# A change to a kernel

A Trainium2 kernel in raw Bass. Each change is traced through the code before it is run; then its result is given, and at the end why.

## The inputs

From the reference program:

~~~python
D_MODEL = 1024
BATCH = 1
SEQ = 256
DEPTH = 4
CTX_LEN = 256
GRID_W = 64
N_MIXERS = 3
EPS = 1e-6
NA_HEADS = 16
NA_HEAD_DIM = D_MODEL // NA_HEADS
NA_KH = 8
NA_KW = 16
NA_SCALE = NA_HEAD_DIM ** -0.5
RET_HEADS = 4
RET_QK_DIM = D_MODEL // RET_HEADS
RET_V_DIM = 2 * D_MODEL // RET_HEADS
RET_CHUNK = 128
ROPE_BASE = 10000.0
CONV_WIDTH = 31
FFN_HIDDEN = 2816
FFN_CONV_WIDTH = 3
N_NA_LAYERS = (DEPTH + 2) // 3
N_RET_LAYERS = (DEPTH + 1) // 3
N_CONV_LAYERS = DEPTH // 3
kernel_name = 'hybrid_na_retnet_conformer_dit'
F32 = jnp.float32
_drawn_inputs = setup_inputs
def setup_inputs(seed: int = 0) -> dict:
    key = jax.random.key(seed)
    ks = iter(jax.random.split(key, 48))
    D = D_MODEL
    def nrm(shape, scale):
        return jax.random.normal(next(ks), shape, F32) * scale
    base_logit = jnp.log(jnp.power(2.0, 5.0 + jnp.arange(RET_HEADS, dtype=F32)) - 1.0)
    return {
        'x': nrm((BATCH, SEQ, D), 1.0),
        'c': nrm((BATCH, D), 1.0),
        'ctx': nrm((BATCH, CTX_LEN, D), 1.0),
        'c_ctx': nrm((D,), 1.0),
        'ada_w': nrm((DEPTH, D, 6 * D), D ** -0.5),
        'ada_b': nrm((DEPTH, 6 * D), 0.02),
        'norm_mix': 1.0 + nrm((DEPTH, D), 0.1),
        'norm_ffn': 1.0 + nrm((DEPTH, D), 0.1),
        'na_w_qkv': nrm((N_NA_LAYERS, D, 3 * D), D ** -0.5),
        'na_w_o': nrm((N_NA_LAYERS, D, D), D ** -0.5),
        'na_q_gain': 1.0 + nrm((N_NA_LAYERS, NA_HEAD_DIM), 0.1),
        'na_k_gain': 1.0 + nrm((N_NA_LAYERS, NA_HEAD_DIM), 0.1),
        'na_rpb': nrm((N_NA_LAYERS, NA_HEADS, 2 * NA_KH - 1, 2 * NA_KW - 1), 0.1),
        'ret_w_q': nrm((N_RET_LAYERS, D, RET_HEADS * RET_QK_DIM), D ** -0.5),
        'ret_w_k': nrm((N_RET_LAYERS, D, RET_HEADS * RET_QK_DIM), D ** -0.5),
        'ret_w_v': nrm((N_RET_LAYERS, D, RET_HEADS * RET_V_DIM), D ** -0.5),
        'ret_w_g': nrm((N_RET_LAYERS, D, RET_HEADS * RET_V_DIM), D ** -0.5),
        'ret_w_o': nrm((N_RET_LAYERS, RET_HEADS * RET_V_DIM, D), (RET_HEADS * RET_V_DIM) ** -0.5),
        'ret_gn_gain': 1.0 + nrm((N_RET_LAYERS, RET_HEADS * RET_V_DIM), 0.1),
        'ret_decay_logit': base_logit + nrm((N_RET_LAYERS, 2, RET_HEADS), 0.1),
        'cv_w_pw1': nrm((N_CONV_LAYERS, D, 2 * D), D ** -0.5),
        'cv_b_pw1': nrm((N_CONV_LAYERS, 2 * D), 0.02),
        'cv_w_dw': nrm((N_CONV_LAYERS, CONV_WIDTH, D), CONV_WIDTH ** -0.5),
        'cv_b_dw': nrm((N_CONV_LAYERS, D), 0.02),
        'cv_ln_g': 1.0 + nrm((N_CONV_LAYERS, D), 0.1),
        'cv_ln_b': nrm((N_CONV_LAYERS, D), 0.02),
        'cv_w_pw2': nrm((N_CONV_LAYERS, D, D), D ** -0.5),
        'cv_b_pw2': nrm((N_CONV_LAYERS, D), 0.02),
        'ffn_w_up': nrm((DEPTH, D, 2 * FFN_HIDDEN), D ** -0.5),
        'ffn_w_dw': nrm((DEPTH, FFN_CONV_WIDTH, FFN_HIDDEN), FFN_CONV_WIDTH ** -0.5),
        'ffn_b_dw': nrm((DEPTH, FFN_HIDDEN), 0.02),
        'ffn_w_down': nrm((DEPTH, FFN_HIDDEN, D), FFN_HIDDEN ** -0.5),
    }
def setup_inputs(seed=0):
    import zlib
    import numpy as np
    out = dict(_drawn_inputs(seed))
    spreads = {}
    factors = {'na_q_gain': 4.091,
     'na_k_gain': 4.361,
     'na_rpb': 8.0,
     'cv_b_pw1': 8.0,
     'cv_b_dw': 8.0,
     'cv_ln_b': 8.0,
     'cv_b_pw2': 6.909,
     'ffn_b_dw': 3.375}
    for name, (base, spread) in spreads.items():
        noise = np.random.default_rng([zlib.crc32(name.encode()), seed]).standard_normal(out[name].shape)
        drawn = base * np.exp(spread * noise) if base else spread * noise
        out[name] = __import__('jax').numpy.asarray(drawn.astype(out[name].dtype))
    for name, factor in factors.items():
        out[name] = (out[name] * factor).astype(out[name].dtype)
    return out
~~~

## The kernel

This version passes the check below. Parts that the changes do not touch are left out, as marked.

~~~python
from contextlib import ExitStack
import numpy as np
import concourse.bass as bass
from concourse import mybir
F32 = mybir.dt.float32
F32R = mybir.dt.float32r
ALU = mybir.AluOpType
ACT = mybir.ActivationFunctionType
AX = mybir.AxisListType.X
P = 128
D = 1024
C = D // P
CTX = 256
SEQ = 256
T = CTX + SEQ
# ... lines 16 to 25 left out
NA_KW = 16
# ... lines 27 to 30 left out
RET_QK = D // RET_HEADS
RET_V = 2 * D // RET_HEADS
# ... lines 33 to 40 stand in the diff
FFN_H = 2816
FC = FFN_H // P
DOWN = (8, 8, 6)
SLOTS = 4
LEAD = 3
GROUP = 8 * P
# ... lines 47 to 50 left out
ADA_QK = 4
ADA_FIRST = ADA_START + ADA_QK
QUAD = P // 4
COND_SLOTS = 3
# ... lines 55 to 64 left out
class Step:
    def __init__(self, first, per=0, i=0):
        self.first, self.per, self.i = first, per, i
        self.slot = first % SLOTS
        self.n = first + per * i
        self.lap = first // SLOTS + (per // SLOTS) * i
    def ahead(self, k):
        return Step(self.first + k, self.per, self.i)
# ... lines 73 to 75 left out
    for layer in range(DEPTH):
        p = {"mix": group, "mix_tile": tile, "mix_ready": ready}
# ... lines 78 to 112 left out
        self.last = layer == DEPTH - 1
# ... lines 114 to 136 left out
def peeled(engine, count):
    yield 0, True
    if count > 1:
# ... lines 140 to 146 stand in the diff
        def sb(name, shape, dt=F32):
            return ctx.enter_context(nc.sbuf_tensor(name, shape, dt))
        def sem(name):
            return ctx.enter_context(nc.semaphore(name))
        X = sb("X", [P, C, T])
        Hhi = sb("Hhi", [P, C, T], F32R)
        Hlo = sb("Hlo", [P, C, T], F32R)
        Whi = sb("Whi", [P, SLOTS, GROUP], F32R)
        with nc.sbuf_tensor("raw", [P, SLOTS, GROUP], F32) as raw:
            pass
        Wlo = sb("Wlo", [P, SLOTS, GROUP], F32R)
        with nc.sbuf_tensor("scores_lo", [P, 6, T], F32R) as scores_lo:
# ... lines 159 to 167 left out
        scale = sb("scale", [P, 2, C, 2])
# ... lines 169 to 178 left out
        cvf = csilu[:, :, :].rearrange("p c r -> p (c r)")[:, 0:C * CONV_W].rearrange("p (c w) -> p c w", w=CONV_W)
        fff = sb("fff", [P, DEPTH, FC, 4])
        one = sb("one", [P, P])
        one_head = sb("one_head", [P, P])
        ident = sb("ident", [P, P])
# ... lines 184 to 192 left out
        def region(*tensors):
            with ExitStack() as stack:
                return [stack.enter_context(nc.sbuf_tensor(n, s, dt)) for n, s, dt in tensors]
# ... lines 196 to 220 left out
        Ahi_all, Vhi, Vlo = region(("Ahi", [P, 2 * C, T], F32R), ("Vhi", [P, TB, 2 * D], F32R),
                                   ("Vlo", [P, TB, 2 * D], F32R))
        OT, = region(("OT", [P, RET_VC, T], F32))
        Yhi, Ylo = region(("Yhi", [P, RET_VC, T], F32R), ("Ylo", [P, RET_VC, T], F32R))
        _, rope_t = region(("ret_skip", [P, 2 * C * T + 2 * TB * 2 * D], F32), ("rope_t", [P, 4, SEQ], F32))
        A = [[hb[:, 0, :], square[:, 0, :], square[:, 1, :]], [hb[:, 1, :], root[:, :], total[:, :]]]
        Ahi = [[Ahi_all[:, j, :] for j in (2 * h, 2 * h + 1, C + 2 * h)] for h in range(RET_HEADS)]
# ... lines 228 to 239 stand in the diff
        ada_used = sem("ada_used")
        v_made = sem("v_made")
# ... lines 242 to 248 left out
        raw_loaded = [sem(f"raw_loaded{s}") for s in range(SLOTS)]
# ... lines 250 to 254 left out
        weights_used = sem("weights_used")
        tile_free = sem("tile_free")
# ... lines 257 to 314 left out
        gate_silu = sem("gate_silu")
        y_made = sem("y_made")
# ... lines 317 to 326 stand in the diff
        pool_begun = sem("pool_begun")
        product_made = sem("product_made")
        pool_added = sem("pool_added")
        conv_done = sem("conv_done")
# ... lines 331 to 348 left out
        LN_SQUARES = [total[:, :], square[:, 0, :], square[:, 1, :], hb[:, 0, :],
                      root[:, :], hb[:, 1, :], square[:, 0, :], square[:, 1, :]]
# ... lines 351 to 358 stand in the diff
            return 1 + 2 * (C - 1) + 2 * (HALVED[r] == 2) if r else 0
        def sum_first(r):
# ... lines 361 to 396 left out
        def _(sp):
            for src, dst in FIRST_CONSTS:
                full = dst[tuple(slice(None) for _ in dst.shape)]
                sp.dma_start(full, src).then_inc(first_loaded, 16)
            for nth, piece in enumerate(FIRST_SLICES):
                if nth == 2:
                    for s in range(SLOTS):
                        sp.dma_start(raw[:, s, :], weights[s, :, :]).then_inc(raw_loaded[s], 16)
                for q in range(4 * piece, 4 * piece + 4):
                    sp.dma_start(ada_raw[:, q, :], ada[q, :, :]).then_inc(first_ada[q], 16)
            def load_ada(n):
                if n:
                    sp.wait_ge(ada_used, n)
                for q in range(4):
                    sp.dma_start(ada_ring[:, q, :], ada[4 * (ADA_START + n) + q, :, :]).then_inc(ada_loaded[q], 16)
            def refill(first, laps):
                with sp.Fori(0, laps) as i:
                    for s in range(SLOTS):
# ... lines 415 to 427 stand in the diff
            last = layers[-1]
            sp.wait_ge(tile_free, FREE0 + last["down_tile"] + C)
            sp.dma_start(out, X[:, :, XT]).then_inc(out_stored, 16)
            sp.wait_ge(out_stored, 16)
        @block.gpsimd
        def _(pool):
# ... lines 434 to 437 left out
            def add_square(r, nth, c, tok):
                g.tensor_tensor(square[:, c % 2, tok], X[:, c, tok], X[:, c, tok], ALU.mult).then_inc(sum_step, 1)
                pool.wait_ge(sum_step, sum_first(r) + 2 + 2 * nth)
                g.tensor_tensor(total[:, tok], total[:, tok], square[:, c % 2, tok], ALU.add).then_inc(sum_step, 1)
            def scale_weights(n, per=0, i=0):
                pool.wait_ge(cond_weighed, weighed(n) + per * i)
                w = cond_w[:, n % COND_SLOTS, :]
                g.tensor_tensor(w, w, cond[:, 0, :], ALU.mult).then_inc(cond_scaled, 1)
            def after_residual(r, tile0, tok):
                clear_total(r, tok)
                whole = C - 1 - (HALVED[r] == 2)
                for c in range(whole):
                    pool.wait_ge(tile_free, FREE0 + tile0 + 1 + c)
                    add_square(r, c, c, tok)
                if whole == C - 2:
                    pool.wait_ge(ctx_added, ctx_first(r) + 1)
                    add_square(r, whole, whole, CT)
                    pool.wait_ge(tile_free, FREE0 + tile0 + 1 + whole)
                    add_square(r, whole + 1, whole, XT)
            def pairs_staged(layer):
# ... lines 458 to 462 left out
                for half in range(2):
                    if half:
                        pool.wait_ge(rel_ready, 2 * j + 1)
                    for par in range(2):
                        for a in range(6):
                            at = (j * NA_HEADS + some * half) * RPB_H * RPB_W + (a + 5 - par) * RPB_W - 48
                            src = bass.AP(rpb.tensor, at, [[1, GRID_W], [RPB_H * RPB_W, some], [1, GRID_W]])
                            dst = rel_in[:, :, :].rearrange("p (h a) k -> p h a k", a=6)
                            g.dma_start(dst[64 * par:64 * par + 64, :, a, :], src).then_inc(rel_loaded, 16)
# ... lines 472 to 484 left out
                for n, (i, par, b) in enumerate(h.units):
                    if b < 2:
                        pool.wait_ge(inverted, h.u0 // 2 + n // 2 + 1)
                        g.tensor_scalar(prob[n % 6][:, CT], prob[n % 6][:, CT], rinv[:, n // 2 % 4, par:par + 1], None,
                                        ALU.mult).then_inc(narrow_scaled, 1)
# ... lines 490 to 498 left out
            for layer, p in enumerate(layers):
# ... lines 500 to 502 left out
                    out_tile = p["mix_tile"] + 24
                elif layer % 3 == 1:
                    def add(dst, a0, b0):
                        return g.tensor_tensor(dst, decay_t[:, 0, a0:a0 + CTX], decay_t[:, 1, b0:b0 + CTX], ALU.add)
                    for h in range(RET_HEADS):
# ... lines 508 to 513 left out
                        for b, (left, right) in enumerate((((P, 3 * P), (3 * P, P)), ((0, 2 * P), (2 * P, 0)),
# ... lines 515 to 517 left out
                            add(A[h % 2][b][:, CT], *left).then_inc(mask_made, 1)
                            add(A[h % 2][b][:, XT], *right).then_inc(mask_made, 1)
                    pool.wait_ge(ret_out, 3 * RET_HEADS)
# ... lines 521 to 529 stand in the diff
                            pool.wait_ge(product_made, i + 1)
                            if n == 0:
                                pool.wait_ge(pool_begun, c + 1)
                            else:
                                pool.wait_ge(pool_added, i)
                            g.tensor_tensor(pooled[:, c % 2, :], pooled[:, c % 2, :], products[:, i % PRODUCTS, :],
# ... lines 536 to 542 left out
                    out_tile = p["mix_tile"] + 16
# ... lines 544 to 551 left out
        def _(pe):
# ... lines 553 to 564 left out
            def tile(index, static, groups, hi, lo, tok, ready=None):
                pe.wait_ge(tile_free, index + 1)
                dst, k, count = bank[static % 4], 0, sum(n for _, n in groups)
                for st, n in groups:
                    pe.wait_ge(lo_split, st.n + 1)
                    for q in range(n):
                        if ready:
                            pe.wait_ge(ready[0], ready[1] + k + 1)
                        last = three(dst[:, tok], st, slice(P * q, P * q + P), hi[:, k, tok], lo[:, k, tok],
                                     k == 0, k == count - 1)
                        k += 1
                    last.then_inc(weights_used, 1)
            def two_tiles(index, steps, tok, ready):
                pe.wait_ge(tile_free, index + 2)
                pe.wait_ge(lo_split, steps[1].n + 1)
                for k in range(C):
                    pe.wait_ge(h_ready, ready + k + 1)
                    for m in range(2):
                        last = three(bank[m][:, tok], steps[m], slice(P * k, P * k + P), Hhi[:, k, tok],
                                     Hlo[:, k, tok], k == 0, k == C - 1)
                        if k == C - 1:
                            last.then_inc(weights_used, 1)
            def three_tiles(index, steps, ready, r):
# ... lines 588 to 592 left out
                pe.wait_ge(tile_free, index + 2)
                pe.wait_ge(lo_split, steps[1].n + 1)
# ... lines 595 to 614 left out
            def last_halves(index, tiles, groups, hi, lo, r):
# ... lines 616 to 625 left out
                done = 0
                for m in tiles:
                    k = 0
                    for st, n in groups[m]:
                        for q in range(n):
# ... lines 631 to 636 left out
                            k, done = k + 1, done + 1
# ... lines 638 to 689 left out
                pe.wait_ge(tile_free, p["mix_tile"] + 4)
# ... lines 691 to 727 left out
            def na(layer, p):
# ... lines 729 to 735 left out
                for nth, tok in ((0, ALL), (1, XT if last_layer else ALL)):
                    for i, first in ((0, True), (1, False)) if layer == 0 else peeled(pe, 2):
                        steps = [Step(p["mix"] + 8 * nth + m, 4, i) for m in range(4)]
# ... lines 739 to 749 left out
                            three_tiles(p["mix_tile"], steps[:3], p["mix_ready"], 2 * layer)
# ... lines 751 to 753 left out
                                tile(p["mix_tile"] + k, m, [(steps[m], C)], Hhi, Hlo, tok)
# ... lines 755 to 806 left out
                        pe.wait_ge(tile_free, FREE0 + p["mix_tile"] + 2 * C + TB)
                    if s == 1:
                        pe.wait_ge(tile_free, FREE0 + p["mix_tile"] + 2 * C + 2 * TB)
# ... lines 810 to 823 left out
                    tile(p["mix_tile"] + 24 + m, m, groups[m], Hhi, Hlo, tok)
                if not last_layer:
                    last_halves(p["mix_tile"] + 28, (2, 3), groups[4:], Hhi, Hlo, 1)
            def retention(p):
                for i, first in peeled(pe, 4):
                    if first:
                        three_tiles(p["mix_tile"], [Step(p["mix"] + m) for m in range(3)], p["mix_ready"], 2)
                    for m in range(3 if first else 0, 4):
                        tile(p["mix_tile"] + m + 4 * i, m, [(Step(p["mix"] + m, 4, i), C)], Hhi, Hlo, ALL)
                tokens_major(p["v"], 4, p["mix_tile"] + 16)
                pe.wait_ge(rope_step, 17)
                def scores(h):
                    for kb in range(TB):
                        if h and kb < 3:
                            pe.wait_ge(weighted, 3 * (h - 1) + kb + 1)
                        elif h == 0 and kb in (0, 2):
                            pe.wait_ge(tile_free, FREE0 + p["mix_tile"] + (28 if kb == 0 else 29))
                        dst = bank[kb][:, :] if kb < 2 else bank[2][:, CTX * (kb - 2):CTX * (kb - 1)]
# ... lines 842 to 846 left out
                def mix_values(h):
                    for kb in range(TB):
                        pe.wait_ge(score_lo, 3 * h + min(kb, 2) + 1)
                        for b in range(0 if kb < 2 else 2, TB):
                            if h and kb == 0:
                                pe.wait_ge(gn_done, TB * (h - 1) + b + 1)
                            if h == 0 and kb == 0 and b == 0:
                                pe.wait_ge(tile_free, FREE0 + p["mix_tile"] + 32)
                            at = P * b if kb < 2 else CTX * (kb - 2) + P * (b - 2)
                            hi, lo = (a[min(kb, 2)][:, at:at + P] for a in (Ahi[h], Alo[h % 2]))
# ... lines 857 to 870 left out
                            tile(p["mix_tile"] + 32 + m, m, [(Step(p["g"] + m), C)], Hhi, Hlo, ALL)
                    mix_values(h)
                tile(p["mix_tile"] + 34, 2, [(Step(p["g"] + 2), C)], Hhi, Hlo, ALL)
# ... lines 874 to 882 left out
                        tile(p["mix_tile"] + 32 + m + 4 * i, m, [(Step(p["g"] + m, 4, i), C)], Hhi, Hlo, ALL)
                groups = [[(Step(p["o"] + 2 * m), 8), (Step(p["o"] + 2 * m + 1), 8)] for m in range(C)]
                for m in range(C - 1):
                    tile(p["mix_tile"] + 48 + m, m, groups[m], Yhi, Ylo, ALL,
                         (tile_free, FREE0 + p["mix_tile"] + 32) if m == 0 else None)
                last_halves(p["mix_tile"] + 52, (3,), groups[4:], Yhi, Ylo, 3)
            def conv(p):
                def gated(c):
                    steps = [Step(p["mix"] + 2 * c + m) for m in range(2)]
                    if c == 0:
                        three_tiles(p["mix_tile"], steps + [steps[1].ahead(1)], p["mix_ready"], 4)
                    else:
                        for m in range(1 if c == 1 else 0, 2):
                            tile(p["mix_tile"] + 2 * c + m, 2 * c + m, [(steps[m], C)], Hhi, Hlo, ALL)
# ... lines 897 to 912 stand in the diff
                        for i in range(n_added * C - PE_ADDS, n_added * C):
                            pe.wait_ge(product_made, i + 1)
                            last = t.matmul(bank[6 + k][:, :], ident[:, :], products[:, i % PRODUCTS, :],
                                            start=False, stop=i == n_added * C - 1)
                    last.then_inc(conv_done, 1)
# ... lines 918 to 923 left out
                for c in range(C):
                    if c + 1 < C:
                        gated(c + 1)
# ... lines 927 to 939 stand in the diff
                    for b in range(TB):
# ... lines 941 to 950 stand in the diff
                        two_tiles(p["mix_tile"] + 16, [Step(p["o"] + m) for m in range(2)], ALL, p["o_ready"])
                    for m in range(2 if first else 0, 4 if first else 2):
                        tile(p["mix_tile"] + 16 + m + 4 * i, m, groups[m if first else 4 + m], Hhi, Hlo, ALL)
                last_halves(p["mix_tile"] + 20, (2, 3), groups[4:], Hhi, Hlo, 5)
            def ffn(layer, p):
# ... lines 956 to 963 left out
                for i, first in peeled(pe, FC // 2):
                    steps = [Step(p["up"] + m, 4, i) for m in range(4)]
# ... lines 966 to 1004 left out
        def _(act):
            a = nc.scalar
            def split_group(st):
                act.wait_ge(raw_loaded[st.slot], 16 * (st.lap + 1))
                a.activation(Whi[:, st.slot, :], raw[:, st.slot, :], ACT.Copy).then_inc(hi_split, 1)
            def split(st):
                st = st.ahead(LEAD)
                if not isinstance(st.n, int) or st.n < n_groups:
                    split_group(st)
# ... lines 1014 to 1065 left out
            def na(layer, p):
# ... lines 1067 to 1122 left out
                def exponentials(n):
# ... lines 1124 to 1128 left out
                    a.activation(prob[n % 6][:, keys], bank[n % 4][:, keys], ACT.Exp, bias=peak[:, n % 4:n % 4 + 1],
                                 scale=1.0 if b < 2 else -1.0, accum_out=psum_p[:, n // 2 % 4, par:par + 1]).then_inc(exped, 1)
# ... lines 1131 to 1154 left out
            def retention(p):
                act.wait_ge(weights_used, p["mix"])
                act.dma_start(cos_sin[:, :, :], rope).then_inc(cos_loaded, 16)
                act.dma_start(cvf, cv_filter).then_inc(cos_loaded, 16)
                act.wait_ge(lg_step, 2)
                a.activation(small[:, 1, :], small[:, 0, :], ACT.Exp, scale=-1.0).then_inc(lg_step, 1)
# ... lines 1161 to 1165 left out
                for i in bodies(act, 2):
                    for y in range(2):
                        for quarter in range(4):
                            split(Step(p["v"] + 4 * y + quarter, 8, i))
                        act.wait_ge(weights_used, Step(p["v"] + 4 * y + 3, 8, i).n + 1)
# ... lines 1171 to 1174 left out
                def decays(h):
                    act.wait_ge(dist_loaded, 16 * (h + 1))
                    for way in range(2):
                        lg = log_gamma[:, RET_HEADS * way + h:RET_HEADS * way + h + 1]
                        a.activation(decay_t[:, way, :], decay_t[:, way, :], ACT.Exp, scale=lg).then_inc(decayed, 1)
                def high_scores(h):
                    act.wait_ge(ret_scored, 3 * h + 3)
                    for b in range(3):
                        act.wait_ge(weighted, 3 * h + b + 1)
                        a.activation(Ahi[h][b], A[h % 2][b], ACT.Copy).then_inc(score_hi, 1)
# ... lines 1185 to 1197 left out
                for c in range(RET_VC):
                    act.wait_ge(gn_turned, c + 1)
                    a.activation(OT[:, c, :], bank[4 + c % 4][:, :], ACT.Copy).then_inc(ot_copied, 1)
                a.preload_act_table(ACT.Silu)
                for i, first in peeled(act, 4):
                    for m in range(4):
                        st = Step(p["g"] + m, 4, i)
                        act.wait_ge(weights_used, st.n + 1)
# ... lines 1206 to 1209 left out
                        a.activation(Yhi[:, m + 4 * i, :], ring[m], ACT.Copy).then_inc(y_hi, 1)
                a.preload_act_table(ACT.Sqrt)
# ... lines 1212 to 1230 stand in the diff
                    act.wait_ge(weights_used, steps[1].n + 1)
                    a.activation(glu_s[:, k, :], bank[2 * k + 1][:, :], ACT.Sigmoid,
                                 bias=cvb[:, 1, c:c + 1]).then_inc(glu_sigmoid, 1)
                    if c == 0:
# ... lines 1235 to 1251 stand in the diff
                        if n == 0:
                            if c >= 2:
                                act.wait_ge(taps_summed, c - 1)
                            a.activation(pooled[:, k, :].rearrange("p (s n) -> p s n", s=2), window, ACT.Copy, scale=w)\
                                .then_inc(pool_begun, 1)
                            continue
                        i = n_added * c + n - 1
                        if i >= PRODUCTS:
# ... lines 1260 to 1267 stand in the diff
                    if c >= 6:
                        act.wait_ge(ln_added, c - 5)
                    a.activation(LN_SQUARES[c], Wc[:, c, :], ACT.Square).then_inc(ln_square, 1)
                act.wait_ge(ln_used, 1)
                a.activation(token_root[:, :], bank[5][:, 0:2 * TB], ACT.Sqrt, bias=eps[:, :], scale=1.0 / D)\
                    .then_inc(ln_root, 1)
                a.preload_act_table(ACT.Silu)
                for c in range(C):
                    act.wait_ge(ln_scaled, c + 1)
                    a.activation(hb[:, c % 2, :], hb[:, c % 2, :], ACT.Silu, bias=cvb[:, 4, c:c + 1],
                                 scale=cvb[:, 3, c:c + 1]).then_inc(ln_silu, 1)
                    act.wait_ge(ln_silu, c + 1)
                    a.activation(Hhi[:, c, :], hb[:, c % 2, :], ACT.Copy).then_inc(h_hi, 1)
# ... lines 1281 to 1283 left out
            def ffn(layer, p):
# ... lines 1285 to 1290 left out
                for i in bodies(act, FC // 2):
                    for m in range(4):
                        split(Step(p["up"] + m, 4, i))
                        k = m // 2
                        act.wait_ge(tile_free, FREE0 + p["up_tile"] + m + 1 + 4 * i)
                        if m % 2 == 0:
                            a.activation(cv[:, k, tok], cv[:, k, tok], ACT.Gelu_apprx_tanh).then_inc(gelu_done, 1)
                        else:
                            a.activation(Ghi[:, k + 2 * i, tok], cv[:, k, tok], ACT.Copy).then_inc(g_hi, 1)
# ... lines 1300 to 1349 left out
        def _(dve):
# ... lines 1351 to 1355 left out
            def split(st):
                st = st.ahead(LEAD)
                if not isinstance(st.n, int) or st.n < n_groups:
                    split_group(st)
            mod_slices = mod[:, :, :, :].rearrange("p l c s -> p (l c) s")
            bias_slices = bias_ada[:, :, :].rearrange("p l c -> p (l c)")
            def weigh(n, scratch, per=0, i=0, follows=True):
                slot = n % COND_SLOTS
# ... lines 1364 to 1375 left out
            def cond_store(n, per=0, i=0):
                slot, k = n % COND_SLOTS, 4 * ADA_FIRST + n
# ... lines 1378 to 1633 left out
            def retention(p):
# ... lines 1635 to 1644 left out
                for i in bodies(dve, 4):
                    for k in range(2):
# ... lines 1647 to 1657 left out
                        v.tensor_copy(QKr[:, j + 1, CT], second[:, CT]).then_inc(tile_free, 1)
                        dve.wait_ge(tile_free, FREE0 + p["mix_tile"] + 2 * k + 2 + 4 * i)
# ... lines 1660 to 1664 left out
                for i in bodies(dve, 2):
                    for y in range(2):
                        for quarter in range(4):
                            split(Step(p["v"] + 4 * y + quarter, 8, i))
                        for b in range(TB):
                            dve.wait_ge(ret_v_hi, TB * y + b + 1 + 2 * TB * i)
                            at = bass.ts(2 * i + y, 512)
                            v.tensor_tensor(Vlo[:, b, at], bank[V_BANKS[y][b]][:, :], Vhi[:, b, at].bitcast(F32),
                                            ALU.subtract).then_inc(tile_free, 1)
                def weighted_scores(h):
                    for b in range(3):
                        dve.wait_ge(ret_scored, 3 * h + b + 1)
                        dve.wait_ge(mask_made, 6 * h + 2 * b + 2)
                        v.scalar_tensor_tensor(A[h % 2][b], bank[b][:, :], RET_QK ** -0.5, A[h % 2][b],
                                               ALU.mult, ALU.mult).then_inc(weighted, 1)
# ... lines 1680 to 1684 left out
                for h in range(RET_HEADS):
# ... lines 1686 to 1698 left out
                    for b in range(TB):
                        v.tensor_scalar(On[:, b, RET_V * h:RET_V * (h + 1)], bank[4 + b][:, :], mv[:, b, 0:1],
                                        sd4[:, b:b + 1], ALU.subtract, ALU.mult).then_inc(gn_done, 1)
                    if h == 2:
                        split(Step(p["g"]))
                for i, first in peeled(dve, 4):
                    for m in range(4):
                        dve.wait_ge(gate_silu, m + 1 + 4 * i)
                        v.scalar_tensor_tensor(ring[m], OT[:, m + 4 * i, :], gn[:, bass.ds(m + 4 * i, 1)],
                                               ring[m], ALU.mult, ALU.mult).then_inc(y_made, 1)
# ... lines 1709 to 1712 left out
                        v.tensor_tensor(Ylo[:, m + 4 * i, :], ring[m], Yhi[:, m + 4 * i, :].bitcast(F32),
                                        ALU.subtract).then_inc(tile_free, 1)
                projected(1, 0, p["o"], 2, ALL, lambda m: ())
            def conv(p):
                sums = [bank[b][:, :].rearrange("p (s n) -> p s n", s=2) for b in (4, 5)]
                z4 = odd[:, :, :].rearrange("p k (s n) -> p k s n", s=2)
                inside = slice(CONV_PAD, CONV_PAD + CTX)
                def add_pe_taps(c):
                    dve.wait_ge(conv_done, c + 1)
                    dve.wait_ge(tap_done, (len(taps) + 1) * (c + 1))
                    v.scalar_tensor_tensor(odd[:, c % 2, :], bank[6 + c % 2][:, :], cvb[:, 2, c:c + 1], odd[:, c % 2, :],
                                           ALU.add, ALU.add).then_inc(pe_taps_in, 1)
                    dve.wait_ge(pe_taps_in, c + 1)
# ... lines 1726 to 1739 stand in the diff
                    if c == 0:
                        split(steps[0])
                    dve.wait_ge(tile_free, FREE0 + p["mix_tile"] + 2 * c + 1)
                    dve.sem_inc(tile_free, 1)
                    done = (len(taps) + 1) * c
                    for n, tap in enumerate(taps):
                        w = cvf[:, c, tap:tap + 1]
                        acc = sums[n % 2]
                        if n < 2:
                            v.tensor_scalar(acc, U[:, k, :, tap:tap + CTX], w, None, ALU.mult).then_inc(tap_done, 1)
                        else:
                            dve.wait_ge(tap_done, done + n - 1)
# ... lines 1752 to 1764 stand in the diff
                add_pe_taps(C - 1)
                dve.wait_ge(ln_stat, 1)
                for c in range(C):
                    v.tensor_tensor(Wc[:, c, :], Wc[:, c, :], bank[0][:, :], ALU.subtract).then_inc(ln_centred, 1)
# ... lines 1769 to 1785 left out
                for c in range(C):
                    if c >= 2:
                        dve.wait_ge(h_ready, p["o_ready"] + c - 1)
                    v.tensor_tensor(hb[:, c % 2, :], Wc[:, c, :], bank[4][:, :], ALU.mult).then_inc(ln_scaled, 1)
# ... lines 1790 to 1792 left out
                def biased_out(c, src, tok):
                    dve.wait_ge(tile_free, FREE0 + p["mix_tile"] + 16 + c - 1)
                    v.tensor_scalar(glu_s[:, c % 2, tok], src[:, tok], cvb[:, 5, c:c + 1], None, ALU.add)\
                        .then_inc(cv_y, 1)
                for c in range(C - 2):
                    st = Step(p["o"] + c)
                    dve.wait_ge(weights_used, st.n + 1)
# ... lines 1800 to 1803 left out
                def add(c, src, half, hs, done):
                    if half == 0:
                        dve.wait_ge(tile_free, FREE0 + p["mix_tile"] + 16 + c - 1)
# ... lines 1807 to 1811 left out
            def ffn(layer, p):
# ... lines 1813 to 1815 left out
                for i, first in peeled(dve, FC // 2):
                    for m in range(4):
                        st = Step(p["up"] + m, 4, i)
                        k, j = m // 2, m // 2 + 2 * i
                        dve.wait_ge(weights_used, st.n + 1)
                        if m % 2 == 0:
# ... lines 1822 to 1825 left out
                            v.tensor_scalar(c3, u3, f[:, 0, 1:2], f[:, 0, 3:4], ALU.mult, ALU.add).then_inc(ffn_tap, 1)
                            dve.wait_ge(ffn_tap, 2 * FC * layer + 2 * k + 1 + 4 * i)
                            v.scalar_tensor_tensor(c3[:, :, 1:], u3[:, :, :-1], f[:, 0, 0:1], c3[:, :, 1:],
                                                   ALU.mult, ALU.add).then_inc(ffn_tap, 1)
                            dve.wait_ge(ffn_tap, 2 * FC * layer + 2 * k + 2 + 4 * i)
                            v.scalar_tensor_tensor(c3[:, :, :-1], u3[:, :, 1:], f[:, 0, 2:3], c3[:, :, :-1],
                                                   ALU.mult, ALU.add).then_inc(tile_free, 1)
# ... lines 1833 to 1846 left out
            dve.sem_inc(tile_free, FREE0)
# ... lines 1848 to 1889 left out
def _stream(a):
    parts = []
    for layer in range(DEPTH):
# ... lines 1893 to 1904 left out
        up = _whole(a["ffn_w_up"][layer]).reshape(2, FC, P, GROUP).transpose(1, 0, 2, 3)
        parts.append(up.reshape(-1, P, GROUP))
        down = _tile_groups(a["ffn_w_down"][layer])
        down = np.pad(down, ((0, 0), (0, 0), (0, 24 - FC), (0, 0)))
        parts.append(down.reshape(C, P, 3, GROUP).transpose(0, 2, 1, 3).reshape(-1, P, GROUP))
    return np.concatenate(parts)
# ... lines 1911 to 1916 stand in the diff
    inside = (col[None, :] >= start[:, None]) & (col[None, :] < start[:, None] + NA_KW)
    na_mask = np.tile(np.where(inside, 0.0, -FAR), (2, 1)).astype(np.float32)
    t = np.arange(SEQ)
    n_freq = RET_QK // 4
    inv = np.power(np.float32(10000.0), -np.arange(n_freq, dtype=np.float32) / np.float32(n_freq)).astype(np.float32)
    ang = np.concatenate([(t // GRID_W).astype(np.float32)[None, :] * inv[:, None],
# ... lines 1923 to 1934 left out
def kernel(**inputs):
# ... lines 1936 to 1939 left out
    arrays = {
# ... lines 1941 to 1946 left out
        "gain": _per_feature(np.stack([a["norm_mix"], a["norm_ffn"]], axis=1)),
        "na_gain": np.tile(np.stack([a["na_q_gain"], a["na_k_gain"]], axis=1), (1, 1, 2)).transpose(2, 0, 1),
        "rpb": a["na_rpb"][..., ::-1],
        "decay": np.broadcast_to(a["ret_decay_logit"][0].reshape(1, -1), (P, 2 * RET_HEADS)),
        "gn_gain": _per_feature(a["ret_gn_gain"][0]),
# ... lines 1952 to 1957 stand in the diff
    }
    arrays = {k: np.ascontiguousarray(v) for k, v in arrays.items()}
    nc = bacc.Bacc("TRN2", target_bir_lowering=False, num_devices=1)
    aps = {k: nc.dram_tensor(f"in_{k}", v.shape, mybir.dt.from_np(v.dtype), kind="ExternalInput").ap()
# ... lines 1962 to 1967 left out
~~~

## The check

Each version is built for the chip and then run in the instruction-level simulator with its race detector on. The run must end, and the outputs must be finite and agree with the reference within bounds. A version can fail by a data race, a semaphore race, a deadlock, NaN or inf, wrong values, a read of memory that it has not written, or a refusal by the build. The simulator fills memory that was never written with NaN and refuses most reads of bytes that still belong to an earlier tile. The race detector takes semaphore waits and drains, with what follows from them, as order. Queue order serves between TensorE's matmuls and transposes, except in the row-tile case below; on another engine it does not order a compute instruction's write after an earlier compute instruction's read, whatever the distance. It also counts as data races, when nothing orders them, two engines on one PSUM bank and 32-partition quadrant, reads included; two matmuls from different row tiles of one tiling mode into one bank and quadrant; and two Pool instructions in which different Q7 cores both read or both write the same 16 partitions, the cores being counted from each operand's start partition. A wait on an engine's compute instruction covers its earlier compute instructions. Most reads of SBUF or PSUM bytes last written under another tensor's name are refused, padding included.

## Change 1, to the kernel above

~~~diff
--- before.py
+++ after.py
@@ -33,8 +33,9 @@
 RET_VC = 2 * D // P
 DIST_W = 5 * P
 CONV_W = 31
-PE_TAPS = 7
-POOL_EDGE = 5
+QUADS = 3
+PE_TAPS = 4 * QUADS
+EDGES = (5, 4)
 PRODUCTS = 6
 PE_ADDS = 4
 CONV_PAD = CONV_W // 2
@@ -140,7 +141,7 @@
         with engine.Fori(1, count) as i:
             yield i, False
 def build(nc, x, ada, weights, ada_in, ada_bias, gain, na_gain, rpb, na_mask, rope, decay, dist, gn_gain,
-          cv_bias, cv_filter, ffn_filter, ones, head_ones, identity, out):
+          cv_bias, cv_filter, quad, ffn_filter, ones, head_ones, identity, out):
     layers, n_groups = plan()
     ctx = ExitStack()
     with ctx:
@@ -228,12 +229,15 @@
         Alo = [[scores_lo[:, j, :] for j in (0, 3, 4)], [scores_lo[:, j, :] for j in (1, 5, 2)]]
         ring = [hb[:, 0, :], hb[:, 1, :], square[:, 0, :], square[:, 1, :]]
         prob = ring + [root[:, :], total[:, :]]
-        U, Uhi, Ulo, odd, Wc, glu_s, Dhi, Dlo, w_hi, w_lo, one_d, pooled, products = region(
-            ("U", [P, 2, 2, CTX + 2 * CONV_PAD], F32), ("Uhi", [P, 2, 2, CTX + 2 * CONV_PAD], F32R),
-            ("Ulo", [P, 2, 2, CTX + 2 * CONV_PAD], F32R), ("odd", [P, 2, T], F32), ("Wc", [P, C, T], F32),
-            ("glu_s", [P, 2, T], F32), ("Dhi", [P, 2, PE_TAPS, P], F32R), ("Dlo", [P, 2, PE_TAPS, P], F32R),
-            ("w_hi", [P, C, PE_TAPS], F32R), ("w_lo", [P, C, PE_TAPS], F32R), ("one_d", [P, P], F32),
-            ("pooled", [P, 2, T], F32), ("products", [P, PRODUCTS, T], F32))
+        SPAN = CTX + 4 * (QUADS - 1)
+        U, odd, Wc, glu_s, one_d, pooled, products, shifted, taps_diagonal, quad_in = region(
+            ("U", [P, 2, 2, CTX + 2 * CONV_PAD], F32), ("odd", [P, 2, T], F32), ("Wc", [P, C, T], F32),
+            ("glu_s", [P, 2, T], F32), ("one_d", [P, P], F32),
+            ("pooled", [P, 2, T], F32), ("products", [P, PRODUCTS, T], F32),
+            ("shifted", [P, 2, 4, 2, SPAN], F32), ("taps_diagonal", [P, C, 4 * QUADS, QUAD], F32),
+            ("quad_in", [P, C * 4 * QUADS + QUAD], F32))
+        quad_w = quad_in[:, 0:C * 4 * QUADS].rearrange("p (c w) -> p c w", c=C)
+        quad_one = quad_in[:, C * 4 * QUADS:]
         bank = [ctx.enter_context(nc.psum_tensor(f"bank{b}", [P, 512], F32)) for b in range(8)]
         first_ada = [sem(f"first_ada{s}") for s in range(16)]
         ada_loaded = [sem(f"ada_loaded{s}") for s in range(4)]
@@ -317,10 +321,9 @@
         y_hi = sem("y_hi")
         glu_sigmoid = sem("glu_sigmoid")
         pads_cleared = sem("pads_cleared")
-        filter_split = sem("filter_split")
+        quad_loaded = sem("quad_loaded")
         diag_made = sem("diag_made")
-        u_hi = sem("u_hi")
-        u_lo = sem("u_lo")
+        u_shifted = [sem(f"u_shifted{k}") for k in range(2)]
         tap_done = sem("tap_done")
         taps_summed = sem("taps_summed")
         pe_taps_in = sem("pe_taps_in")
@@ -351,8 +354,9 @@
         FREE0 = 4
         mid = CONV_W // 2
         pe_first = mid - PE_TAPS // 2
-        pe_taps = list(range(pe_first, pe_first + PE_TAPS))
-        pool_taps = [*range(POOL_EDGE), *range(CONV_W - POOL_EDGE, CONV_W)]
+        COPIES = 16 * 16
+        pe_taps = range(pe_first, pe_first + PE_TAPS)
+        pool_taps = [*range(EDGES[0]), *range(CONV_W - EDGES[1], CONV_W)]
         taps = [k for k in range(CONV_W) if k not in pe_taps and k not in pool_taps]
         n_added = len(pool_taps) - 1
         def sum_steps(r):
@@ -415,13 +419,33 @@
                         sp.wait_ge(weights_used, first + s + 1 + SLOTS * i)
                         sp.dma_start(raw[:, s, :], weights[first + SLOTS + s + SLOTS * i, :, :])\
                             .then_inc(raw_loaded[s], 16)
+            def shift_copies(p, c):
+                if c >= 2:
+                    sp.wait_ge(conv_done, c - 1)
+                sp.wait_ge(tile_free, FREE0 + p["mix_tile"] + 2 * c + 1)
+                for g in range(4):
+                    for n in range(4):
+                        sp.dma_start(shifted[QUAD * n:QUAD * (n + 1), c % 2, g, :, :],
+                                     U[QUAD * g:QUAD * (g + 1), c % 2, :, pe_first + n:pe_first + n + SPAN])\
+                            .then_inc(u_shifted[c % 2], 16)
+            def refill_and_shift(p):
+                for n in range(2 * C):
+                    sp.wait_ge(weights_used, p["mix"] + n + 1)
+                    st = Step(p["mix"] + n + SLOTS)
+                    sp.dma_start(raw[:, st.slot, :], weights[st.n, :, :]).then_inc(raw_loaded[st.slot], 16)
+                    if n % 2:
+                        shift_copies(p, n // 2)
             load_ada(0)
             for layer, p in enumerate(layers):
+                done = 0
                 if layer == 0:
                     for n in range(1, ADA_QK):
                         refill(p["mix"] + SLOTS * (n - 1), 1)
                         load_ada(n)
-                done = SLOTS * (ADA_QK - 1) if layer == 0 else 0
+                    done = SLOTS * (ADA_QK - 1)
+                if layer % 3 == 2:
+                    refill_and_shift(p)
+                    done = 2 * C
                 refill(p["mix"] + done, (p["up"] - p["mix"] - done) // SLOTS)
                 refill(p["up"], FC // 2)
                 refill(p["down"], (p["end"] - p["down"]) // SLOTS - (layer == DEPTH - 1))
@@ -521,9 +545,15 @@
                     out_tile = p["mix_tile"] + 48
                 else:
                     pool.wait_ge(norm_summed, upto(r, XT))
-                    for t in (U, Uhi, Ulo):
-                        g.memset(t[:, :, :, 0:CONV_PAD].bitcast(F32), 0.0).then_inc(pads_cleared, 1)
-                        g.memset(t[:, :, :, CTX + CONV_PAD:].bitcast(F32), 0.0).then_inc(pads_cleared, 1)
+                    g.dma_start(quad_in[:, :], quad).then_inc(quad_loaded, 16)
+                    g.memset(U[:, :, :, 0:CONV_PAD], 0.0).then_inc(pads_cleared, 1)
+                    g.memset(U[:, :, :, CTX + CONV_PAD:], 0.0).then_inc(pads_cleared, 1)
+                    pool.wait_ge(quad_loaded, 16)
+                    for c in range(C):
+                        g.tensor_tensor(taps_diagonal[:, c, :, :],
+                                        quad_one.unsqueeze(1).to_broadcast([P, 4 * QUADS, QUAD]),
+                                        quad_w[:, c, :].unsqueeze(2).to_broadcast([P, 4 * QUADS, QUAD]), ALU.mult)\
+                            .then_inc(diag_made, 1)
                     for c in range(C):
                         for n in range(n_added - (PE_ADDS if c == C - 1 else 0)):
                             i = n_added * c + n
@@ -897,16 +927,16 @@
                 def taps_of(c):
                     k = c % 2
                     pe.wait_ge(diag_made, c + 1)
-                    pe.wait_ge(u_lo, c + 1)
+                    pe.wait_ge(u_shifted[k], COPIES * (c // 2 + 1))
                     if c >= 2:
                         pe.wait_ge(taps_summed, c - 1)
-                    for n, tap in enumerate(pe_taps):
-                        window = slice(tap, tap + CTX)
-                        hi, lo = Uhi[:, k, :, window], Ulo[:, k, :, window]
-                        dst = bank[6 + k][:, :].rearrange("p (s n) -> p s n", s=2)
-                        t.matmul(dst, Dhi[:, k, n, :], hi, start=n == 0, stop=False)
-                        t.matmul(dst, Dhi[:, k, n, :], lo, start=False, stop=False)
-                        last = t.matmul(dst, Dlo[:, k, n, :], hi, start=False, stop=n == PE_TAPS - 1 and c < C - 1)
+                    for n in range(QUADS):
+                        for g in range(4):
+                            strip = slice(QUAD * g, QUAD * (g + 1))
+                            last = t.matmul(bank[6 + k][strip, :].rearrange("p (s n) -> p s n", s=2),
+                                            taps_diagonal[:, c, QUADS * g + n, :],
+                                            shifted[:, k, g, :, 4 * n:4 * n + CTX],
+                                            start=n == 0, stop=n == QUADS - 1 and c < C - 1)
                     if c == C - 1:
                         for done in range(3):
                             mean_of(done)
@@ -927,13 +957,12 @@
                     taps_of(c)
                 def keep_warm(count):
                     for n in range(count):
-                        t.matmul(bank[2][:, :], Dhi[:, 0, 0, :], Dhi[:, 0, 0:4, :].rearrange("p n q -> p (n q)"),
-                                 start=True, stop=True)
+                        t.matmul(bank[2][:, 0:CTX], one[:, :], shifted[:, 0, 0, 0, 0:CTX], start=True, stop=True)
                 for c in range(3, C):
                     if c == C - 1:
-                        keep_warm(3)
+                        keep_warm(2)
                     mean_of(c)
-                keep_warm(26)
+                keep_warm(14)
                 for n, (done, count, part) in enumerate(((ln_added, 3, total), (ln_added_too, 2, root),
                                                          (ln_square, C, LN_SQUARES[C - 1]))):
                     pe.wait_ge(done, count)
@@ -941,10 +970,10 @@
                         last = t.matmul(bank[5][:, 2 * b:2 * b + 2], part[:, P * b:P * b + P], one[:, 0:2],
                                         start=n == 0 and b == 0, stop=n == 2 and b == TB - 1)
                 last.then_inc(ln_used, 1)
-                keep_warm(6)
+                keep_warm(3)
                 pe.wait_ge(ln_diagonal, 1)
                 t.matmul(bank[4][:, :], one[:, :], diagonal[:, :], start=True, stop=True).then_inc(ln_spread, 1)
-                keep_warm(14)
+                keep_warm(7)
                 groups = [[(Step(p["o"] + m), C)] for m in range(C)]
                 for i, first in ((0, True), (1, False)):
                     if first:
@@ -1212,19 +1241,8 @@
                 for m in range(2 * C - 2):
                     split(Step(p["o"] + m))
             def conv(p):
-                def diagonals(c):
-                    if c >= 2:
-                        act.wait_ge(conv_done, c - 1)
-                    for n in range(PE_TAPS):
-                        a.activation(Dhi[:, c % 2, n, :], ident[:, :], ACT.Identity,
-                                     scale=w_hi[:, c, n:n + 1].bitcast(F32))
-                        last = a.activation(Dlo[:, c % 2, n, :], ident[:, :], ACT.Identity,
-                                            scale=w_lo[:, c, n:n + 1].bitcast(F32))
-                    last.then_inc(diag_made, 1)
                 a.preload_act_table(ACT.Sigmoid)
                 act.wait_ge(cos_loaded, 32)
-                a.activation(w_hi[:, :, :], cvf[:, :, pe_first:pe_first + PE_TAPS], ACT.Copy).then_inc(filter_split, 1)
-                act.wait_ge(filter_split, 2)
                 for c in range(C):
                     k = c % 2
                     steps = [Step(p["mix"] + 2 * c + m) for m in range(2)]
@@ -1235,17 +1253,9 @@
                         split(steps[0])
                     act.wait_ge(tile_free, FREE0 + p["mix_tile"] + 2 * c + 1)
                     if c == 0:
-                        act.wait_ge(pads_cleared, 6)
-                    if c >= 2:
-                        act.wait_ge(conv_done, c - 1)
-                    a.activation(Uhi[:, k, :, CONV_PAD:CONV_PAD + CTX], U[:, k, :, CONV_PAD:CONV_PAD + CTX],
-                                 ACT.Copy).then_inc(u_hi, 1)
-                    if c == 0:
-                        diagonals(0)
+                        act.wait_ge(pads_cleared, 2)
                     for m in range(1 if c == 0 else 0, 2):
                         split(steps[m])
-                    if c == 1:
-                        diagonals(1)
                     for n, tap in enumerate(pool_taps):
                         window = U[:, k, :, tap:tap + CTX]
                         w = cvf[:, c, tap:tap + 1]
@@ -1260,8 +1270,6 @@
                             act.wait_ge(pool_added, i - PRODUCTS + 1)
                         a.activation(products[:, i % PRODUCTS, :].rearrange("p (s n) -> p s n", s=2), window, ACT.Copy,
                                      scale=w).then_inc(product_made, 1)
-                    if 0 < c < C - 1:
-                        diagonals(c + 1)
                 a.preload_act_table(ACT.Sqrt)
                 for c in range(C):
                     act.wait_ge(ln_centred, c + 1)
@@ -1726,14 +1734,13 @@
                     dve.wait_ge(pool_added, n_added * (c + 1) - (PE_ADDS if c == C - 1 else 0))
                     v.tensor_tensor(Wc[:, c, :], odd[:, c % 2, :], pooled[:, c % 2, :], ALU.add).then_inc(taps_summed, 1)
                 v.tensor_scalar(one_d[:, :], one[:, :], 1.0 / D, None, ALU.mult)
-                dve.wait_ge(filter_split, 1)
-                v.tensor_tensor(w_lo[:, :, :], cvf[:, :, pe_first:pe_first + PE_TAPS], w_hi[:, :, :].bitcast(F32),
-                                ALU.subtract).then_inc(filter_split, 1)
-                dve.wait_ge(pads_cleared, 6)
+                dve.wait_ge(pads_cleared, 2)
                 for c in range(C):
                     k = c % 2
                     steps = [Step(p["mix"] + 2 * c + m) for m in range(2)]
                     dve.wait_ge(glu_sigmoid, c + 1)
+                    if c >= 2:
+                        dve.wait_ge(u_shifted[k], COPIES * (c // 2))
                     pair = glu_s[:, k, :].rearrange("p (s n) -> p s n", s=2)
                     v.scalar_tensor_tensor(U[:, k, :, inside], bank[2 * k][:, :].rearrange("p (s n) -> p s n", s=2),
                                            cvb[:, 0, c:c + 1], pair, ALU.add, ALU.mult).then_inc(tile_free, 1)
@@ -1752,13 +1759,9 @@
                             v.scalar_tensor_tensor(z4[:, k, :, :] if n == len(taps) // 2 * 2 - 1 else acc,
                                                    U[:, k, :, tap:tap + CTX], w, acc, ALU.mult, ALU.add)\
                                 .then_inc(tap_done, 1)
-                        if n == 1:
-                            dve.wait_ge(u_hi, c + 1)
-                            v.tensor_tensor(Ulo[:, k, :, inside], U[:, k, :, inside],
-                                            Uhi[:, k, :, inside].bitcast(F32), ALU.subtract).then_inc(u_lo, 1)
-                        if n == (1 if c == 1 else 3) and c or n == 8:
-                            split(steps[1 if n == 8 else 0])
-                        if n == 11 and c:
+                        if n == (1 if c == 1 else 3) and c or n == 6:
+                            split(steps[1 if n == 6 else 0])
+                        if n == 8 and c:
                             add_pe_taps(c - 1)
                     dve.wait_ge(tap_done, done + len(taps))
                     v.tensor_tensor(odd[:, k, :], odd[:, k, :], bank[4][:, :], ALU.add).then_inc(tap_done, 1)
@@ -1911,6 +1914,11 @@
 def _per_feature(v):
     v = v.reshape(v.shape[:-1] + (-1, P))
     return np.moveaxis(v, -1, 0)
+def _quads(w):
+    first = CONV_W // 2 - PE_TAPS // 2
+    taps = w[first:first + PE_TAPS].reshape(QUADS, 4, C, 4, QUAD)
+    taps = taps.transpose(1, 4, 2, 3, 0).reshape(P, C * 4 * QUADS)
+    return np.concatenate([taps, np.tile(np.eye(QUAD, dtype=np.float32), (4, 1))], axis=1)
 def _constants():
     col = np.arange(GRID_W)
     start = np.clip(col - NA_KW // 2, 0, GRID_W - NA_KW)
@@ -1952,6 +1960,7 @@
         "cv_bias": _per_feature(np.stack([a["cv_b_pw1"][0, :D], a["cv_b_pw1"][0, D:], a["cv_b_dw"][0],
                                           a["cv_ln_g"][0], a["cv_ln_b"][0], a["cv_b_pw2"][0]])),
         "cv_filter": _per_feature(a["cv_w_dw"][0]).transpose(0, 2, 1),
+        "quad": _quads(a["cv_w_dw"][0]),
         "ffn_filter": _per_feature(np.concatenate([a["ffn_w_dw"], a["ffn_b_dw"][:, None]], axis=1))
         .transpose(0, 1, 3, 2),
         **_constants(),
~~~

### Trace

1. Diff in order.
 - Constants: `QUADS = 3`, `PE_TAPS = 12`, `EDGES = (5, 4)`. `build` gains the `quad` input.
 - Region: Uhi, Ulo, Dhi, Dlo, w_hi, w_lo go. `shifted`, `taps_diagonal`, `quad_in` come.
 - Semaphores: `filter_split`, `u_hi`, `u_lo` go. `quad_loaded`, `u_shifted[2]` come.
 - SP: `shift_copies`, `refill_and_shift`, and `done` for layer 2.
 - Pool: quad DMA, two memsets of U, eight products into `taps_diagonal`.
 - PE: taps as 12 matmuls into 32-partition strips of bank 6+k; `keep_warm` has new operands.
 - ACT: splits of U, diagonals and `conv_done` waits go.
 - DVE: Ulo and w_lo go, a `u_shifted` wait comes, split and `add_pe_taps` positions move.
 - Host: `_quads` and the array entry.

2. Tap partition. `pe_first` = 15-6 = 9, so PE takes taps 9..20. Pool takes 0..4 and 27..30, nine taps, `n_added` = 8. DVE takes 5..8 and 21..26, ten taps. The sum is 31 with none repeated.

3. Window bounds. SPAN = 256+8 = 264. For n=0 the copy reads U columns 9..272, for n=3 columns 12..275; U has 286. The matmul reads `4 * n:4 * n + CTX`, at most 8..263, inside 264. All four partition blocks (n) and all four g are written, so every byte a matmul reads is written under `shifted`.

4. Are the values right? `shifted[32n+j, k, g, s, x]` = U[32g+j, s, 9+n+x]. With quad index q the matmul needs at row 32n+j, column j the weight of tap 9+4q+n, channel 128c+32g+j. `_quads` reshapes to (q, n, c, g, j) and transposes to (n, j, c, g, q), giving column 12c+3g+q. The device reads `QUADS * g + n` of slice c: the same column. `quad_one` is a 32-identity repeated four times, so the product is the stacked diagonal. Shapes are [P,12,32] from [P,1,32] and [P,12,1]. The numbers agree.

5. Space. New region: 4576+4096+16384+4096+512+4096+12288+16896+12288+512 = 75744 bytes, against 69984 before. The overlapping retention region has 32768×3 = 98304 bytes before `rope_t`. The stack maximum does not grow.

6. PSUM strips. Each output is 32 partitions starting at 0, 32, 64, 96 with K=128, so the row tile is the same and only the column tile changes. The Trainium skill's TensorE page allows a column tile at each of those starts. Its PSUM page says `first_mm` clears a bank on the quadrants written, so `start=n == 0` for g=1 leaves strip 0 alone. For c=7 the `ident` matmuls use start=False over 128 rows; all four strips have set bits in all 512 columns, so they accumulate. `last` is g=3 of n=2, and matmuls complete in order, so `conv_done` covers the other strips.

7. Could an early `u_shifted` value mislead? Sixteen DMAs of 16 make 256. PE waits 256·(c//2+1): c=0 and 1 need 256, c=4 needs 768, c=7 needs 1024 on its own k. The batch of c+2 waits `conv_done` c+1, which PE raises after its own wait on batch c. So no two batches on one semaphore overlap, and the full total proves all sixteen.

8. Write of U(c) over DMA reads of U(c-2). DVE waits `COPIES * (c // 2)`: c=2 and 3 need 256, c=6 needs 768. That is exactly the batch of c-2. ACT's reads of U(c-2) precede sigmoid(c) on ACT, covered by `glu_sigmoid` c+1. DVE's own tap reads are covered by the last `tap_done` wait.

9. Does a copy start before U(c) or its pads are ready? SP waits `tile_free` FREE0+mix_tile+2c+1, raised by the U write, and DVE has waited `pads_cleared` 2 before it. Writes of `shifted` for c wait `conv_done` c-1, the reader of c-2. Closed.

10. Deadlock on SP. At n=2c+1 SP has issued group mix+2c+5 before the copies, then waits for U(c) and conv(c-2). U(c) follows DVE trip c-1, whose last split is group 2c+2, loaded at n=2c-2. `add_pe_taps(c-2)` in that trip needs taps_of(c-2), thus copies at n=2c-3. PE runs taps_of(c-2) before gated(c), so `weights_used` mix+2c+2 comes with it. ACT trip c splits 2c+3 and 2c+4, loaded at n=2c-1 and 2c. For c=0, group 3 is preloaded and 4 comes at n=0. At c=7, group 18 is loaded at n=14. Nothing waits forward.

11. Refill arithmetic. The function loads mix+4..mix+19; the following refill starts at mix+16, waits mix+17 and loads mix+20. No gap. Layer 0 keeps done = 12.

12. ACT's removed waits. `conv_done` guarded Uhi and the diagonals. `pooled` still waits `taps_summed`, and products wait `pool_added` i-5; at i=63 that is 58, and Pool reaches 60. PE adds 60..63, whose slots are not rewritten. `glu_s[k]` was consumed before `tile_free` of c-2, which ACT waited.

13. DVE. Ten taps: n=9 writes odd through bank 5, n=8 ends bank 4, then odd adds bank 4 after `tap_done` 11c+10. `add_pe_taps(c-1)` at n=8 waits 11c, already reached, and its `pe_taps_in` wait covers the earlier read of odd[k] before n=9 writes it. The first tap's overwrite of bank 4 follows the `tile_free` wait on the U write, which covers the previous add.

14. `keep_warm` reads `shifted[:, 0, ...]`, last written by c=6 and waited in taps_of(6). It writes bank 2 after taps_of(7), whose copies follow DVE's read of bank 2 for U(7). Closed.

15. Pool. The quad DMA and memsets follow `norm_summed`; the products follow `quad_loaded` 16. All operands are SBUF and start at partition 0, so each Q7 core keeps its partitions. PE waits `diag_made` c+1. Whether `unsqueeze` and `to_broadcast` occur elsewhere is in lines left out.

16. Weighing: the riskiest new access is the DMA read of U against DVE's rewrite, closed by `dve.wait_ge(u_shifted[k], COPIES * (c // 2))`. The residue is builder acceptance of the strip matmul and hidden uses of the region. No fault was found, so the forecast is a pass.

Verdict before the run: it passes the check (chance of passing: 80 in 100).

### Result

The version passed the check. It also gave the right result on a Trainium2 chip.

## Why change 1 passed

A near version failed with a semaphore race:

~~~text
SemaphoreRace: PE (I-7302) waits for semaphore $207 u_shifted >= 256, which can be met by SP (I-426) (incremented it to 16), SP (I-427) (incremented it to 32), SP (I-428) (incremented it to 48), SP (I-429) (incremented it to 64), SP (I-430) (incremented it to 80), SP (I-431) (incremented it to 96), SP (I-432) (incremented it to 112), SP (I-433) (incremented it to 128), SP (I-434) (incremented it to 144), SP (I-435) (incremented it to 160), SP (I-436) (incremented it to 176), SP (I-437) (incremented it to 192), SP (I-438) (incremented it to 208), SP (I-439) (incremented it to 224), SP (I-440) (incremented it to 240), SP (I-441) (incremented it to 256) and also by SP (I-427) (incremented it to [cut]
~~~

From that version to this one (the hunks that bear on the fault; 2 others are left out):

~~~diff
--- before.py
+++ after.py
@@ -324,5 +324,5 @@
         quad_loaded = sem("quad_loaded")
         diag_made = sem("diag_made")
-        u_shifted = sem("u_shifted")
+        u_shifted = [sem(f"u_shifted{k}") for k in range(2)]
         tap_done = sem("tap_done")
         taps_summed = sem("taps_summed")
@@ -428,5 +428,5 @@
                         sp.dma_start(shifted[QUAD * n:QUAD * (n + 1), c % 2, g, :, :],
                                      U[QUAD * g:QUAD * (g + 1), c % 2, :, pe_first + n:pe_first + n + SPAN])\
-                            .then_inc(u_shifted, 16)
+                            .then_inc(u_shifted[c % 2], 16)
             def refill_and_shift(p):
                 for n in range(2 * C):
@@ -928,5 +928,5 @@
                     k = c % 2
                     pe.wait_ge(diag_made, c + 1)
-                    pe.wait_ge(u_shifted, COPIES * (c + 1))
+                    pe.wait_ge(u_shifted[k], COPIES * (c // 2 + 1))
                     if c >= 2:
                         pe.wait_ge(taps_summed, c - 1)
@@ -1742,5 +1741,5 @@
                     dve.wait_ge(glu_sigmoid, c + 1)
                     if c >= 2:
-                        dve.wait_ge(u_shifted, COPIES * (c - 1))
+                        dve.wait_ge(u_shifted[k], COPIES * (c // 2))
                     pair = glu_s[:, k, :].rearrange("p (s n) -> p s n", s=2)
                     v.scalar_tensor_tensor(U[:, k, :, inside], bank[2 * k][:, :].rearrange("p (s n) -> p s n", s=2),
~~~

The place most easily broken is the count that proves a batch of sixteen shift DMAs has landed. Before batch c+1, SP waits for `weights_used`, for U(c+1) and, from batch 2 on, for `conv_done` c; none of these shows that batch c has landed, so batches c and c+1 can be in flight together. In the near version both raise one `u_shifted`, and PE waits `COPIES * (c + 1)`. Its message shows the wait for 256 met by I-426 to I-441 and also by a set that begins at I-427; that the substitute comes from the next batch is likely, since the text is cut.

Here `.then_inc(u_shifted[c % 2], 16)` gives each parity its own semaphore, and PE waits `COPIES * (c // 2 + 1)`. Batch c+2 shares the semaphore of c, but SP first waits `conv_done` c+1, which PE raises after its wait on batch c. So only one batch per semaphore is outstanding, and 256 more means all sixteen landed. DVE's `COPIES * (c // 2)` counts batch c-2 the same way before U is rewritten. The rule comes from the message and from the Trainium skill's DMA page: two DMAs in flight on one semaphore can fill each other's count, so each in-flight slot needs its own.

The trace in hindsight. Step 7 decided it: "no two batches on one semaphore overlap", with the `conv_done` wait as proof. Step 8 carried it to DVE's rewrite of U.

Step 6 says "`conv_done` covers the other strips" for the last strip; for c=7 `last` is an `ident` matmul instead, which step 6 itself mentions as following.

Step 10 says "At n=2c+1 SP has issued group mix+2c+5": `SLOTS` is 4, so n+4 = 2c+5, right.



Steps 5 and 15 rested partly on left-out lines: other uses of the region, and whether `unsqueeze` and `to_broadcast` are accepted. The build and the pass settle those, and the strip matmuls too; the chip run gave the right result.

To carry over. When a change adds batches of DMAs, each waited for by its own total on one semaphore, check that the next batch on that semaphore cannot be issued until a wait has seen the previous batch's full total; alternate buffers in flight together, each waited for by its own total, need separate semaphores.
